# A change to a kernel

A Trainium2 kernel in raw Bass. Each change is traced through the code before it is run; then its result is given, and at the end why.

## The inputs

From the reference program:

~~~python
D_MODEL = 1024
BATCH = 1
SEQ = 512
DEPTH = 1
PLE_DIM = 256
D_MIX = D_MODEL
W_GRP = D_MIX // 4
N_HEADS_GRP = 4
HEAD_DIM = W_GRP // N_HEADS_GRP
GMLP_CHUNK = 128
RGLRU_CONV = 4
RGLRU_C = 8.0
HGRN_CHUNK = 64
POOL_WINDOWS = (2, 4, 8, 16)
D_FF = 2816
FFN_CONV = 3
EPS = 1e-6
COLS_A = 2 * W_GRP
COLS_B = 2 * W_GRP
COLS_C = 4 * W_GRP
COLS_D = W_GRP
OFF_B = COLS_A
OFF_C = OFF_B + COLS_B
OFF_D = OFF_C + COLS_C
D_PROJ = OFF_D + COLS_D
DEPTH_2 = 2
HEAD_DIM_2 = 64
ATTN_Q_HEADS = 8
ATTN_KV_HEADS = 2
ATTN_GROUP = ATTN_Q_HEADS // ATTN_KV_HEADS
ATTN_WIDTH = ATTN_Q_HEADS * HEAD_DIM_2
ATTN_KV_WIDTH = ATTN_KV_HEADS * HEAD_DIM_2
WINDOW = 128
ATTN_BLOCK = 128
RWKV_HEADS = 8
RWKV_WIDTH = RWKV_HEADS * HEAD_DIM_2
DECAY_LORA = 64
ICLR_LORA = 64
GATE_LORA = 128
RWKV_SIZES = (RWKV_WIDTH, RWKV_WIDTH, RWKV_WIDTH, DECAY_LORA, ICLR_LORA, GATE_LORA)
RWKV_COLS = sum(RWKV_SIZES)
RWKV_LN_EPS = 64e-5
RET_HEADS = 8
RET_WIDTH = RET_HEADS * HEAD_DIM_2
RET_CHUNK = 128
def setup_inputs(seed=0):
    out = dict(first_inputs(seed))
    for name, value in second_inputs(seed + 1).items():
        if name != "x":
            out[name + "_2"] = value
    return out
def setup_inputs(seed=0):
    import zlib
    import numpy as np
    out = dict(_drawn_inputs(seed))
    spreads = {}
    factors = {'a_ln_g': 8.0,
     'a_ln_b': 7.787,
     'b_ba': 8.0,
     'b_bx': 8.0,
     'c_norm_g': 5.286,
     'norm2_g': 2.71,
     'norm3_g': 26.327,
     'attn_q_norm_g_2': 8.0,
     'attn_k_norm_g_2': 8.0,
     'attn_sinks_2': 147.906,
     'rwkv_w2_2': 8.0,
     'rwkv_a0_2': 3.614,
     'rwkv_k_k_2': 7.183,
     'rwkv_k_a_2': 5.912,
     'rwkv_lnx_g_2': 6.065,
     'rwkv_lnx_b_2': 5.984,
     'norm2_g_2': 2.706}
    for name, (base, spread) in spreads.items():
        noise = np.random.default_rng([zlib.crc32(name.encode()), seed]).standard_normal(out[name].shape)
        drawn = base * np.exp(spread * noise) if base else spread * noise
        out[name] = jnp.asarray(drawn.astype(out[name].dtype))
    for name, factor in factors.items():
        out[name] = (out[name] * factor).astype(out[name].dtype)
    return out
~~~

## The kernel

This version passes the check below. Parts that the changes do not touch are left out, as marked.

~~~python
from contextlib import ExitStack
import numpy as np
import concourse.bass as bass
from concourse import mybir
F32, F32R, U32 = mybir.dt.float32, mybir.dt.float32r, mybir.dt.uint32
ACT, ALU = mybir.ActivationFunctionType, mybir.AluOpType
AX = mybir.AxisListType
P = 128
T = 512
NT = T // P
D = 1024
DC = D // P
LAYERS = 2
HD = 64
CH = 64
FFC = 2816 // P
PARTS = (8, 8, 6)
EPS = 1e-6
LN_EPS = 64e-5
DECAY = float(np.exp(-0.5))
B1_IN, X_OUT, O_PAIRS, PE_PAIRS = 9, 4, 24, 8
FFN_PAIRS = sum(PARTS) + X_OUT * len(PARTS)
B1_PAIRS = B1_IN + X_OUT + FFN_PAIRS + PE_PAIRS
RW_PAIRS, RET_PAIRS, AT_PAIRS = 7, 8, 3
LAYER_PAIRS = RW_PAIRS + RET_PAIRS + AT_PAIRS + O_PAIRS + X_OUT + FFN_PAIRS
G_N1, G_N2, G_N3, G_FIN, G_L = 0, 1, 2, 3, 4
V_MU, V_W0, V_A0, V_KK, V_KA, V_RK, V_LNG, V_LNB, V_GQ, V_GK, V_SINK = 0, 14, 18, 22, 26, 30, 34, 38, 42, 43, 44
V_N = 52
U_CW, U_CB, U_BA, U_BX, U_LAM, U_CN, U_DS, U_FW, U_FB = 0, 8, 10, 12, 14, 16, 18, 20, 20 + 3 * 2 * FFC
U_N = U_FB + 2 * FFC
def shape_constants():
# ... lines 32 to 37 left out
    c["eps"] = np.tile(np.array([EPS, LN_EPS]), (P, 1))
    half = HD // 2
# ... lines 40 to 53 left out
    row, col = (i % CH)[:, None], np.arange(CH)[None, :]
# ... lines 55 to 58 left out
    lev = [(i[:, None] // (2 * m) == i[None, :] // (2 * m)) & (i[:, None] % (2 * m) < m) & (i[None, :] % (2 * m) >= m)
           for m in (1, 2, 4, 8, 16, 32, 64)]
    c["hgmask"] = np.stack(lev + [np.eye(P, dtype=bool)], 1).astype(np.uint32)
    t = np.arange(T)
    c["reset64"] = np.tile((t % CH != 0) * 1.0, (P, 1))
    c["reset128"] = np.tile((t % P != 0) * 1.0, (P, 1))
# ... lines 65 to 72 left out
KEEP = [("ident", (P,)), ("headones", (P,)), ("ones", (P,)), ("eps", (2,)), ("gains", (9, DC)), ("vec2", (V_N,))]
FIRST = [("hgmask", (8, P)), ("reset128", (T,)), ("invcnt", (2, T)), ("causal", (P,)), ("vec1", (U_N,)),
         ("wa", (2, P)), ("wx", (2, P)), ("dw", (2, P)), ("ws", (4, P)), ("lng", (2 * P,)), ("lnb", (2 * P,)),
         ("bs", (2, P))]
RWKV = [("w2", (4, P)), ("a2", (4, P)), ("g2", (4, P)), ("rwmask", (2 * CH,)), ("lev", (6, CH)),
        ("ident64", (CH,)), ("reset64", (T,))]
RETAT = [("swap", (P,)), ("cos", (T,)), ("sin", (T,)), ("xi", (4, P)), ("dmat", (2, 4, P)), ("zeta", (8,)), ("cdecay", (4,)),
         ("atmask", (NT, 2 * P))]
def build(nc, dram, out):
    ctx = ExitStack()
    with ctx:
        at = [16512]
        def place(name, shape, dt=F32, offset=None):
            n = 4 * int(np.prod(shape))
            if offset is None:
                offset = at[0]
                at[0] += (n + 31) // 32 * 32
            return nc.alloc_sbuf_tensor_at(name, [P, *shape], dt, offset=offset), offset
# ... lines 91 to 99 left out
        K = {}
# ... lines 101 to 112 left out
        KH_LEV, KV_LEV = 2, 4
        def states(n):
            return z[:, 8 + n // 2, (n % 2) * 2 * P:(n % 2 + 1) * 2 * P]
# ... lines 116 to 118 left out
        at[0] = base
# ... lines 120 to 122 left out
        at[0] = base
        for name, shape in RETAT:
            K[name], _ = place(name, shape)
        at[0] = max(end, at[0])
# ... lines 127 to 142 left out
        rw = {}
        for name, shape in (("kk", (T,)), ("sq", (T,)), ("kp", (T,)), ("a", (T,)), ("Lr", (T,)), ("Dl", (T,)), ("eM", (T,)),
                            ("bon", (T,)), ("AR", (NT, 2, P)), ("tokV", (NT, P)), ("tokK", (NT, P)), ("AW", (NT, 2, 2, HD)),
                            ("SCB", (2, NT, 3, CH)), ("SCK", (2, NT, 2, CH)), ("G", (2, NT, CH)), ("X", (2, NT, CH)),
                            ("Y", (2, NT, CH)), ("TL", (2, 2, NT, CH)), ("AU", (2, NT, 2, HD)), ("pc", (NT, 2))):
            if name in ("X", "Y"):
                over = at[0]
                other, size = (("T", (NT, 2, HD)) if name == "X" else ("S", (2 * NT, HD)))
                rw[other], _ = place("rw_" + other, size, offset=over)
            rw[name], _ = place("rw_" + name, shape)
        assert at[0] <= 229376, at[0]
        at[0] = scratch
# ... lines 155 to 162 left out
        at[0] = mixer
# ... lines 164 to 169 left out
        at[0] = mixer
# ... lines 171 to 176 left out
        at[0] = max(end_rt, at[0])
        an["k"], _ = place("an_k", (2, P + T))
        assert at[0] <= 229376, at[0]
        at[0] = mixer
# ... lines 181 to 183 left out
        acc = [ctx.enter_context(nc.psum_tensor(f"acc{s}", [P, T], F32)) for s in range(2)]
        bank = [ctx.enter_context(nc.psum_tensor(f"bank{s}", [P, T], F32)) for s in range(6)]
        def sem(name):
            return ctx.enter_context(nc.semaphore(name))
# ... lines 188 to 205 left out
        s2 = {n: sem("rw_" + n) for n in (
            "z", "lora_in", "wa", "sig", "kks", "L", "exp", "nrm_in", "nrm", "rn", "root", "kh", "ops", "tr", "tok",
            "sc", "scev", "g1", "tl", "y", "yi", "g", "xt", "gev", "w", "wev", "au", "auev", "tq", "tev", "qev", "dd", "y0", "st",
            "yo", "ysb", "ysum", "yc", "ysq", "yvar", "yroot", "gate", "done")}
        s3 = {n: sem("rt_" + n) for n in (
# ... lines 211 to 215 left out
        def bc(ap, n):
            return ap.unsqueeze(2).to_broadcast([ap.shape[0], ap.shape[1], n])
        def mid(ap, n):
            return ap.unsqueeze(1).to_broadcast([ap.shape[0], n, ap.shape[1]])
        def r3(ap, k):
            return ap.rearrange("p (a b) -> p a b", a=k)
        def bits(ap):
            return ap.bitcast(F32)
        def tile_of(t, a, k, n):
            return t[:, a:a + k, bass.ts(n, P)]
        block = ctx.enter_context(nc.Block())
        @block.sync
        def _(sp):
            def load(pairs, names, I0, index=None, from_pair=0):
                def one(i):
                    for s in range(2):
                        src = dram[names[s]] if index is None else dram[names[s]][index]
                        n = src.shape[-1]
                        sp.wait_ge(w_split[s], I0 + i + 1)
                        sp.sem_inc(pe_turn, 1)
                        sp.dma_start(raw[:, s, 0:n], src[i + from_pair, s] if len(src.shape) == 4 else src[i + from_pair]).then_inc(raw_in[s], 16)
                with sp.Fori(0, pairs) as i:
                    one(i)
            for name, _ in KEEP[:-1]:
                sp.dma_start(K[name][:], dram[name]).then_inc(keep_in, 16)
            I = 0
# ... lines 242 to 255 left out
            with sp.Fori(0, LAYERS) as l:
                I = B1_PAIRS + l * LAYER_PAIRS
                sp.dma_start(K["vec2"][:], dram["vec2"][l]).then_inc(layer_in, 16)
                for name, _ in RWKV:
                    sp.dma_start(K[name][:], dram[name][l] if len(dram[name].shape) > 1 + len(dict(RWKV)[name]) else dram[name]).then_inc(layer_in, 16)
                for n, name in ((RW_PAIRS, "w2_rw"), (RET_PAIRS, "w2_ret"), (AT_PAIRS, "w2_at")):
                    load(n, (name, name), I, l); I = I + n
# ... lines 263 to 274 left out
            sp.wait_ge(stored, 16 * DC)
        @block.gpsimd
        def _(pool):
            for s in range(2):
                pool.sem_inc(w_split[s], 1)
            def split_pair(widths, I):
                for s in range(2):
                    n = widths[s] * P
                    pool.wait_ge(raw_in[s], 16 * (I + 1))
                    pool.wait_ge(hi_done[s], I + 1)
                    pool.sem_inc(pool_turn, 1)
                    nc.gpsimd.tensor_scalar(w_hi[:, s, 0:n], raw[:, s, 0:n], 1.0, 0.0, ALU.mult, ALU.add).then_inc(w_half[s], 1)
                    pool.wait_ge(slot_done[s], I + 1)
                    pool.sem_inc(pool_turn, 1)
                    pool.drain()
                    nc.gpsimd.tensor_tensor(w_lo[:, s, 0:n], raw[:, s, 0:n], bits(w_hi[:, s, 0:n]),
                                            ALU.subtract).then_inc(w_split[s], 1)
            def split(pairs, widths, I0):
                with pool.Fori(0, pairs) as i:
                    split_pair(widths, I0 + i)
            def ffn_split(I):
                for n in PARTS:
                    split(n, (DC, DC), I); I = I + n
                    split(X_OUT, (n, n), I); I = I + X_OUT
                return I
            split(B1_IN, (DC, DC), 0)
            tt = nc.gpsimd.tensor_tensor
            pool.wait_ge(s1["free"], 1)
            for j in range(2):
                lj = m1["td"][:, j, 0:T].rearrange("p (n t) -> p n t", n=NT)
                tt(z[:, 8 + j, :].rearrange("p (n t) -> p n t", n=NT), lj[:, :, P - 1:P].to_broadcast([P, NT, P]), lj, ALU.subtract)
            pool.drain()
            pool.sem_inc(s1["ed"], 1)
# ... lines 308 to 314 left out
            A, B = (z[:, s:s + 3, :].rearrange("p (s t) c -> p s (t c)", s=1)[:, 0, 0:2 * (T + 16)].rearrange("p (j c) -> p j c", j=2)
                    for s in (3, 0))
            pool.wait_ge(s1["z"], 9)
            for b in (A, B):
                nc.gpsimd.memset(b[:, :, 0:16], 0.0)
            def kept(dst, src):
                nc.gpsimd.tensor_scalar(dst, src, 1.0, 0.0, ALU.mult, ALU.add)
            def double(dst, src, w, rows, j):
                tt(dst[rows, j, 16:16 + T], src[rows, j, 16:16 + T], src[rows, j, 16 - w:16 - w + T], ALU.add)
            top, low, both = slice(0, HD), slice(HD, P), slice(0, P)
            kept(A[:, :, 16:], z[:, 12:14, :])
            pool.drain()
            double(B, A, 1, both, 0)
            pool.drain()
            double(B, A, 1, both, 1)
            pool.drain()
            kept(A[top, 0, 16:], B[top, 0, 16:])
            pool.drain()
            double(A, B, 2, low, 0)
            pool.drain()
            double(A, B, 2, both, 1)
            pool.drain()
            double(B, A, 4, both, 1)
            pool.drain()
            kept(A[top, 1, 16:], B[top, 1, 16:])
            pool.drain()
            double(A, B, 8, low, 1)
            pool.drain()
            tt(A[:, :, 16:], A[:, :, 16:], K["invcnt"][:], ALU.mult)
            pool.drain()
            tt(z[:, 12:14, :], A[:, :, 16:], z[:, 12:14, :], ALU.subtract)
            pool.drain()
            pool.sem_inc(s1["pool"], 1)
            split(X_OUT, (DC, DC), B1_IN)
            I = ffn_split(B1_IN + X_OUT)
            split(PE_PAIRS, (DC, 2), I)
            with pool.Fori(0, LAYERS) as l:
                I = B1_PAIRS + l * LAYER_PAIRS
                split(RW_PAIRS + 1, (DC, DC), I); I = I + RW_PAIRS
                tl = rw["SCB"][:].rearrange("p h n s t -> p (h n) s t")[:, :, 0, :]
                for j in range(4):
                    split_pair((DC, DC), I + 2 * j + 1)
                    for lev in range(1, 6):
                        if lev == 1:
                            pool.wait_ge(s2["scev"], l * 16 + 4 * j + 2)
                        elif lev > 2:
                            pool.wait_ge(s2["y"], l * 40 + 10 * j + 2 * (lev - 2))
                        pool.sem_inc(pool_turn, 1)
                        nc.gpsimd.tensor_tensor(rw["TL"][:, lev % 2].rearrange("p h n t -> p (h n) t"), tl,
                                                K["lev"][:, lev:lev + 1, :].to_broadcast([P, 8, CH]), ALU.mult)
                        pool.drain()
                        pool.sem_inc(s2["tl"], 1)
                    split_pair((DC, DC), I + 2 * j + 2)
                split(RET_PAIRS - 2 * NT + AT_PAIRS - 1, (DC, DC), I + 2 * NT + 1); I = I + RET_PAIRS + AT_PAIRS
                split(O_PAIRS, (DC, 4), I); I = I + O_PAIRS
                split(X_OUT, (DC, DC), I); I = I + X_OUT
                ffn_split(I)
        @block.tensor
        def _(pe):
            for s in range(2):
                pe.sem_inc(slot_done[s], 1)
                pe.sem_inc(hi_done[s], 1)
            def mm(o, a, b, first, last, shared=False):
                return nc.tensor.matmul(o, a, b, start=first, stop=last, skip_group_check=shared)
            def slot(s, I, a, chunks, early=False):
                hi, lo = a
                if early:
                    pe.wait_ge(w_half[s], I + 1)
                else:
                    pe.wait_ge(w_split[s], I + 2)
                pe.wait_ge(acc_free[s], I + 1)
                pe.sem_inc(pe_turn, 1)
                n = len(chunks)
                for m, v in ((0, hi), (0, lo), (1, hi)):
                    w = (w_hi, w_lo)[m]
                    if early and m == 1:
                        pe.wait_ge(w_split[s], I + 2)
                        pe.sem_inc(pe_turn, 1)
                    for k, c in enumerate(chunks):
                        last = mm(acc[s][:], w[:, s, k * P:(k + 1) * P], v[:, c, :], v is hi and m == 0 and k == 0, m == 1 and k == n - 1)
                    if v is lo:
                        last.then_inc(hi_done[s], 1)
                last.then_inc(slot_done[s], 1)
            def late(s, I, a, chunks, ready, count, order=None):
# ... lines 399 to 402 left out
                for i, k in enumerate(order or range(n)):
                    w, c = slice(k * P, (k + 1) * P), chunks[k]
                    pe.wait_ge(ready, count + i + 1)
                    pe.sem_inc(pe_turn, 1)
# ... lines 407 to 411 left out
            def normed(pairs, I, count, stat):
                late(0, I, xg, full, xg_ready, count)
                stats(stat)
                slot(1, I, xg, full)
                slots(pairs - 1, I + 1, xg, full)
            def three(s, a, k, first, last):
                w = slice(k * P, (k + 1) * P)
                mm(acc[s][:], w_hi[:, s, w], a[0][:, k, :], first, False)
                hi_pass = mm(acc[s][:], w_hi[:, s, w], a[1][:, k, :], False, False)
                return hi_pass, mm(acc[s][:], w_lo[:, s, w], a[0][:, k, :], False, last)
            def hid_slots(I, n, count, ahead=0):
                if not ahead:
                    late(0, I, hid, range(n), hid_ready, count)
                    slot(1, I, hid, range(n))
                else:
                    pe.wait_ge(w_split[0], I + 2)
                    pe.wait_ge(acc_free[0], I + 1)
# ... lines 429 to 444 left out
            def slots(pairs, I0, a, chunks):
                with pe.Fori(0, pairs) as i:
                    for s in range(2):
                        slot(s, I0 + i, a, chunks)
# ... lines 449 to 451 left out
            def stats(count):
                pe.wait_ge(sumsq_ready, count)
                pe.sem_inc(pe_turn, 1)
                mm(bank[5][:], K["ones"][:], sumsq[:], True, True).then_inc(stat_ready, 1)
            def feed_forward(I, hid0, xg0, stat, ahead=0):
                for k, n in enumerate(PARTS):
                    if k == 0:
                        normed(n, I, xg0, stat)
                    else:
                        slots(n, I, xg, full)
                    I = I + n
                    hid_slots(I, n, hid0 + sum(PARTS[:k]), ahead and ahead - n); I = I + X_OUT
                return I
            def head_sums(o, v):
                return mm(o, K["headones"][:], v, True, True)
# ... lines 467 to 470 left out
            def pair(i):
                for s in range(2):
                    slot(s, i, xg, full)
            def transposed(b, src):
                for n in range(NT):
                    for c in range(2):
                        last = nc.tensor.transpose(bank[b + n // 2][:, (2 * (n % 2) + c) * P:(2 * (n % 2) + c + 1) * P],
                                                   src[:, c, n * P:(n + 1) * P], K["ident"][:])
                last.then_inc(s1["vT"], 1)
# ... lines 480 to 506 left out
            for lev in range(8):
                pe.wait_ge(s1["qk"], lev + 1)
                for half in range(2):
                    if count >= 2:
                        pe.wait_ge(s1["scev"], count - 1)
                    elif count == 0:
                        pe.wait_ge(s1["gel"], 1)
                    for p in range(2):
                        for tile in range(2):
                            for j in range(2):
                                sl = slice((2 * half + tile) * P, (2 * half + tile + 1) * P)
                                r = slice(p * HD, (p + 1) * HD)
                                kk, qq = (m1[("tc", "th")[lev % 2]], m1[("tb", "tg")[lev % 2]]) if lev < 7 else (m1["te"], z[:, 6:8, :])
                                last = mm(bank[2 * (count % 2) + p][:, (2 * tile + j) * P:(2 * tile + j + 1) * P],
                                          kk[r, j, sl], qq[r, j, sl], True, True)
# ... lines 522 to 545 left out
            for j in range(2):
                for n in range(1, NT):
                    sl = slice(n * P, (n + 1) * P)
                    mm(bank[4 + j][:, sl], states(n - 1)[:, j * P:(j + 1) * P], z[:, 14 + j, sl], n == 1, False, True)
            pe.wait_ge(s1["scev"], 16)
# ... lines 551 to 567 left out
            I = feed_forward(B1_IN + X_OUT, 0, DC, 2, 10)
# ... lines 569 to 572 left out
                slot(0, I + i, xg, full, early=True)
                slot(1, I + i, em, range(2), early=True)
            stats(4)
            with pe.Fori(0, LAYERS) as l:
                I = B1_PAIRS + l * LAYER_PAIRS
                def after(name, j, k, per):
                    pe.wait_ge(s2[name], l * 4 * per + j * per + k)
                    pe.sem_inc(pe_turn, 1)
                def part(s, I, lo, hi):
                    for k in range(lo, hi):
                        if k == 0:
                            pe.wait_ge(w_half[s], I + 1)
                            pe.sem_inc(pe_turn, 1)
                            pe.wait_ge(acc_free[s], I + 1)
                            pe.sem_inc(pe_turn, 1)
                        if k == 2 * DC:
                            pe.wait_ge(w_split[s], I + 2)
                            pe.sem_inc(pe_turn, 1)
                        w, v, c = (w_hi, w_hi, w_lo)[k // DC], (xg_hi, xg_lo, xg_hi)[k // DC], k % DC
                        last = mm(acc[s][:], w[:, s, c * P:(c + 1) * P], v[:, c, :], k == 0, k == 3 * DC - 1, True)
                        if k == 2 * DC - 1:
                            last.then_inc(hi_done[s], 1)
                        if k == 3 * DC - 1:
                            last.then_inc(slot_done[s], 1)
                both = [(0, 0), (1, 1), (0, 1), (1, 0)]
                half = [slice(0, HD), slice(HD, P)]
                def chunk(n, c):
                    return slice(n * P + c * CH, n * P + (c + 1) * CH)
                def col(n):
                    return slice(n * CH, (n + 1) * CH)
                def lora(j):
                    mm(bank[0][:], K["w2"][:, j, :], z_rw[:, 12, :], True, True)
                    mm(bank[5][:], K["a2"][:, j, :], z_rw[:, 12, :], True, True).then_inc(s2["wa"], 1)
                def sums(j):
                    after("kks", j, 1, 1)
                    after("nrm_in", j, 1, 1)
                    head_sums(bank[0][:], rw["sq"][:])
                    head_sums(bank[1][:], rw["bon"][:]).then_inc(s2["nrm"], 1)
                def mean(j):
                    after("ysb", j, 1, 1)
                    head_sums(bank[2][:], z_rw[:, 4 + j, :]).then_inc(s2["ysum"], 1)
                def variance(j):
                    after("ysq", j, 1, 1)
                    head_sums(bank[3][:], rw["Lr"][:]).then_inc(s2["yvar"], 1)
                    mm(bank[4][:], K["g2"][:, j, :], z_rw[:, 13, :], True, True).then_inc(s2["gate"], 1)
                def rwkv_pair(j):
                    F = I + 2 * j
                    G, X, Y, AU, AW, SCB, SCK = (rw[k] for k in ("G", "X", "Y", "AU", "AW", "SCB", "SCK"))
                    if j > 0:
                        sums(j)
                        mean(j - 1)
                    part(0, F, 0, 24)
                    if j > 0:
                        variance(j - 1)
                    part(1, F, 0, 12)
                    after("kh", j, 1, 1)
                    for n in range(NT):
                        nc.tensor.transpose(bank[0][:, n * P:(n + 1) * P], z_rw[:, 8 + j, n * P:(n + 1) * P], K["ident"][:])
                    for n in range(NT):
                        last = nc.tensor.transpose(bank[5][:, n * P:(n + 1) * P], rw["bon"][:, n * P:(n + 1) * P], K["ident"][:])
                    last.then_inc(s2["tr"], 1)
                    part(1, F, 12, 24)
                    after("ops", j, 1, 1)
                    for n in range(NT):
                        for p, c in both:
                            last = mm(bank[3 + p][half[c], n * P:(n + 1) * P], rw["eM"][half[p], chunk(n, c)],
                                      rw["AR"][half[p], n, :, half[c]], True, True)
                    last.then_inc(s2["sc"], 1)
                    for n in range(NT):
                        nc.tensor.transpose(bank[1][:, n * P:(n + 1) * P], rw["Dl"][:, n * P:(n + 1) * P], K["ident"][:])
                    for n in range(NT):
                        last = nc.tensor.transpose(bank[2][:, n * P:(n + 1) * P], rw["AR"][:, n, 0, :], K["ident"][:])
                    last.then_inc(s2["tr"], 1)
                    after("tok", j, 1, 2)
                    for n in range(NT):
                        for p, c in both:
                            last = mm(bank[(5, 0)[p]][half[c], n * P:(n + 1) * P], rw["kp"][half[p], chunk(n, c)],
                                      rw["AR"][half[p], n, :, half[c]], True, True)
                    last.then_inc(s2["sc"], 1)
                    part(0, F + 1, 0, 6)
                    done_passes = 6
                    def fill(k):
                        nonlocal done_passes
                        lo, hi = done_passes, done_passes + k
                        if lo < 24:
                            part(0, F + 1, lo, min(hi, 24))
                        if hi > 24:
                            part(1, F + 1, max(lo, 24) - 24, hi - 24)
                        done_passes = hi
                    for lev in range(1, 6):
                        after("tl", j, lev, 5)
                        for p in range(2):
                            if lev == 1 and p == 0:
                                after("g1", j, 1, 1)
                            elif lev > 1:
                                after("xt", j, 2 * (lev - 2) + p + 1, 8)
                            if lev == 1 and p == 0:
                                after("tok", j, 2, 2)
                            for n in range(NT):
                                for c in range(2):
                                    last = mm(bank[1 + p][half[c], col(n)], rw["TL"][half[c], lev % 2, p, n, :], X[half[c], p, n, :], True, True)
                            last.then_inc(s2["y"], 1)
                        fill(3)
                        for p in range(2):
                            after("yi", j, 2 * (lev - 1) + p + 1, 10)
                            if lev > 1:
                                after("gev", j, 2 * (lev - 2) + p + 1, 10)
                            for n in range(NT):
                                for c in range(2):
                                    last = mm(bank[3 + p][half[c], col(n)], Y[half[c], p, n, :], G[half[c], p, n, :], True, True)
                            last.then_inc(s2["g"], 1)
                        if lev == 1:
                            after("scev", j, 4, 4)
                            for n in range(NT):
                                for p in range(2):
                                    for c in range(2):
                                        last = mm(bank[5][half[c], n * P + p * HD:n * P + (p + 1) * HD], SCK[half[c], p, n, 0, :],
                                                  rw["tokV"][half[c], n, half[p]], True, True)
                            last.then_inc(s2["w"], 1)
                        elif lev == 2 and j < 3:
                            after("wev", j, 1, 1)
                            lora(j + 1)
                        fill(3)
                    if j < 3:
                        after("sig", j + 1, 1, 1)
                    else:
                        after("wev", j, 1, 1)
                    for p in range(2):
                        after("gev", j, 9 + p, 10)
                        for n in range(NT):
                            for c in range(2):
                                last = mm(bank[p][half[c], n * P:(n + 1) * P], G[half[c], p, n, :],
                                          AW[half[c], n, p].rearrange("p a b -> p (a b)"), True, True)
                        last.then_inc(s2["au"], 1)
                    fill(3)
                    after("auev", j, 2, 2)
                    for n in range(NT):
                        for p, c in both:
                            last = mm(bank[c][half[p], n * P:(n + 1) * P], AU[half[c], p, n, 0, :],
                                      SCB[half[c], p, n, 1:3, :].rearrange("p a b -> p (a b)"), True, True)
                    last.then_inc(s2["tq"], 1)
                    for n in range(NT):
                        for p, c in both:
                            mm(bank[2 + c][half[p], col(n)], SCB[half[c], p, n, 2, :], AU[half[c], p, n, 1, :], n == 0, False, True)
                    for n in range(NT):
                        for p, c in both:
                            last = mm(bank[2 + c][half[p], col(n)], rw["tokK"][half[c], n, half[p]], rw["tokV"][half[c], n, half[p]],
                                      False, True, True)
                    last.then_inc(s2["dd"], 1)
                    for n in range(NT):
                        for p, c in both:
                            mm(bank[4 + c][half[p], col(n)], AU[half[c], p, n, 1, :], SCB[half[c], p, n, 1, :], n == 0, False, True)
                    for n in range(NT):
                        for p, c in both:
                            last = mm(bank[4 + c][half[p], col(n)], rw["tokV"][half[c], n, half[p]], SCK[half[c], p, n, 1, :],
                                      False, False, True)
                    last.then_inc(s2["y0"], 1)
# ... lines 730 to 732 left out
                    for i in range(1, 2 * NT):
                        n, c = i // 2, i % 2
                        after("st", j, i, 7)
                        if i < 2 * NT - 1:
                            for p in range(2):
                                last = mm(bank[2 + c][half[p], col(n)], rw["T"][half[p], n, c, :], rw["S"][half[p], i, :], False, True, True)
                            last.then_inc(s2["dd"], 1)
                        for p in range(2):
                            last = mm(bank[4 + c][half[p], col(n)], rw["S"][half[p], i, :], rw["AR"][half[p], n, 1, half[c]], False, True, True)
                        if i < 2 * NT - 1:
                            fill(1)
# ... lines 744 to 762 left out
                I = I + RW_PAIRS
                for j in range(4):
                    rwkv_pair(j)
                I = I + RET_PAIRS
# ... lines 767 to 781 left out
                I = I + AT_PAIRS
# ... lines 783 to 794 left out
                with pe.Fori(0, NT) as n:
                    it, F = l * NT + n, I + 2 * n
                    def after(name, k, per=1):
                        pe.wait_ge(s3[name], it * per + k)
                        pe.sem_inc(pe_turn, 1)
# ... lines 800 to 811 left out
                    for p in range(2):
                        r = slice(p * HD, (p + 1) * HD)
                        for j in range(4):
                            mm(bank[2 + p][:, j * P:(j + 1) * P], rt["kr"][r, j, :], rt["qr"][r, j, :], True, True)
# ... lines 816 to 821 left out
                    for j in range(4):
                        js = slice(j * P, (j + 1) * P)
                        mm(bank[0][:, js], rt["R"][:, j, :], rt["qx"][:, j, :], j == 0, False, True)
                    for h in range(8):
# ... lines 826 to 828 left out
                    for j in range(4):
                        js = slice(j * P, (j + 1) * P)
                        last = mm(bank[1][:, js], rt["kz"][:, js], rt["vt"][:, js], True, True)
                    last.then_inc(s3["o"], 1)
# ... lines 833 to 836 left out
                I = I + 2 * NT
                pe.wait_ge(s3["rev"], 2 * (l * NT + NT))
                pe.sem_inc(pe_turn, 1)
                with pe.Fori(0, NT) as n:
                    it, F = l * NT + n, I + 2 * n
                    def after(name, k, per=1):
                        pe.wait_ge(s4[name], it * per + k)
                        pe.sem_inc(pe_turn, 1)
                    after("qc", 1)
                    for p in range(2):
                        r = slice(p * HD, (p + 1) * HD)
                        for j in range(4):
                            last = mm(bank[2 * p + j // 2][:, (j % 2) * 2 * P:(j % 2 + 1) * 2 * P], an["q"][r, j, :],
# ... lines 850 to 872 left out
                I = I + 2 * NT
# ... lines 874 to 878 left out
                I = I + DC
# ... lines 880 to 883 left out
        def _(dve):
# ... lines 885 to 887 left out
            def tt(o, a, b, op=ALU.mult):
                return v.tensor_tensor(o, a, b, op)
            def done(s, I):
                dve.wait_ge(slot_done[s], I + 2)
            def splitted(hi, lo, src):
                v.tensor_copy(hi, src)
                dve.drain()
                return tt(lo, src, bits(hi), ALU.subtract)
            def gain_of(g, j):
                return K["gains"][:, g, bass.ds(j, 1)]
            def norm_end(count_root):
                dve.drain()
                dve.sem_inc(sumsq_ready, 1)
                dve.wait_ge(root_ready, count_root)
                dve.sem_inc(dve_turn, 1)
            def add_to_x(I0, rounds=None, final=False):
                def low_half(j):
                    dve.wait_ge(hi_ready, rounds + j + 1)
                    tt(sumsq[:], sumsq[:], bank[2 + j % 2][:], ALU.add)
                    tt(xg_lo[:, j, :], bank[j % 2][:], bits(xg_hi[:, j, :]), ALU.subtract).then_inc(xg_ready, 1)
# ... lines 908 to 922 left out
            def scaled(s, I, dst):
                done(s, I)
                return tt(dst, acc[s][:], rstd[:])
            def hidden(j, gate, val, h=None):
                h = ffn["h"][:] if h is None else h
                tt(h, gate, val)
                dve.drain()
                splitted(hid_hi[:, j, :], hid_lo[:, j, :], h).then_inc(hid_ready, 1)
# ... lines 931 to 945 left out
            def ms(ap, val=0.0):
                return v.memset(ap, val)
# ... lines 948 to 962 left out
            def take(i, dst):
                for s in range(2):
                    scaled(s, i, dst[:, s, :]).then_inc(acc_free[s], 1)
                dve.drain()
                dve.sem_inc(s1["z"], 1)
# ... lines 968 to 970 left out
            vec = K["vec1"]
            def col(k):
                return vec[:, k:k + 1]
            for j in range(2):
# ... lines 975 to 1078 left out
            def decays(lev):
                m, e = 1 << lev, m1[("ta", "tf")[lev % 2]]
                for j in range(2):
                    lj = lf[:, j, :].rearrange("p (b m) -> p b m", m=2 * m)
                    tt(e[:, j, :].rearrange("p (b m) -> p b m", m=2 * m), lj, lj[:, :, m - 1:m].to_broadcast([P, T // (2 * m), 2 * m]), ALU.subtract)
                dve.drain()
                v.scalar_tensor_tensor(e[:], e[:], -1.0, e[:], ALU.mult, ALU.min)
                dve.drain()
                dve.sem_inc(s1["ex"], 1)
            def decayed(lev):
                m, e, k = 1 << lev, m1[("ta", "tf")[lev % 2]], lev % 2
                for second, dst, src in ((1, ("tb", "tg")[k], z[:, 6:8, :]), (0, ("tc", "th")[k], m1["te"][:])):
                    o, a, b = m1[dst][:], e[:], src
                    if lev >= 2:
                        o, a, b = (t.rearrange("p j (b s m) -> p (j b) s m", s=2, m=m)[:, :, second, :] for t in (o, a, b))
                    tt(o, a, b)
                dve.drain()
            def chosen(lev):
                for half in range(2):
                    dve.wait_ge(s1["sc"], 2 * lev + half + 1)
                    for p in range(2):
                        v.copy_predicated(att[:, half, p], mid(K["hgmask"][:, lev, :], 4), r3(bank[2 * half + p][:], 4))
                    dve.drain()
                    dve.sem_inc(s1["scev"], 1)
# ... lines 1103 to 1175 left out
            for k, n in enumerate(PARTS):
# ... lines 1177 to 1180 left out
                with dve.Fori(0, n) as i:
                    c = i + sum(PARTS[:k])
                    for s in range(2):
                        pad, cv = ffn["pad"][:, s, :], bank[s][:]
                        if s == 0:
                            dve.wait_ge(h_act, pre + i) if k else None
                        scaled(s, I + i, pad[:, 2:]).then_inc(acc_free[s], 1)
                        dve.drain()
# ... lines 1189 to 1205 left out
            def embedding_gate(j):
                scaled(0, I + j, ffn["t"][:]).then_inc(acc_free[0], 1)
                dve.drain()
                dve.sem_inc(h_pre, 1)
            def embedding(j):
                dve.wait_ge(h_act, FFC + j + 1)
                done(1, I + j)
                tt(bank[1][:], acc[1][:], ffn["act"][:]).then_inc(acc_free[1], 1)
                dve.drain()
                tt(x[:, j, :], x[:, j, :], bank[1][:], ALU.add)
                dve.drain()
                dve.sem_inc(x_ready, 1)
            def squares(j, count):
                dve.wait_ge(hi_ready, 2 * DC + count)
                tt(sumsq[:], sumsq[:], bank[2 + j % 2][:], ALU.add)
                tt(sumsq_fin, sumsq_fin, bank[4 - 4 * (j % 2)][:], ALU.add)
            def low_half(c, count):
                dve.wait_ge(hi_ready, 2 * DC + count)
                v.scalar_tensor_tensor(xg_lo[:, c, :], x[:, c, :], K["gains"][:, G_L, c:c + 1], bits(xg_hi[:, c, :]),
                                       ALU.mult, ALU.subtract).then_inc(xg_ready, 1)
# ... lines 1226 to 1246 left out
            def pcol(k, n=4):
                return vec2[:, k:k + n]
            with dve.Fori(0, LAYERS) as l:
                I = B1_PAIRS + l * LAYER_PAIRS
# ... lines 1251 to 1259 left out
                def times_fin(c):
                    tt(x[:, c, :], x[:, c, :], rstd_fin)
                def shifted(i, s, j):
                    scaled(s, I + i, hz[:, s, 1:T + 1]).then_inc(acc_free[s], 1)
                    dve.drain()
                    tt(dz, hz[:, s, 0:T], hz[:, s, 1:T + 1], ALU.subtract)
                    dve.drain()
                    v.scalar_tensor_tensor(z_rw[:, j, :], dz, pcol(V_MU + j, 1), hz[:, s, 1:T + 1], ALU.mult, ALU.add)
                    dve.drain()
                def after(name, j, k, per):
                    dve.wait_ge(s2[name], l * 4 * per + j * per + k)
                def say(name, k=1):
                    dve.drain()
                    dve.sem_inc(s2[name], k)
                def in_chunks(ap):
                    return ap.rearrange("p (i t) -> p i t", t=CH)
                kk, sq, kp, ra, Lr, Dl, eM, bon = (rw[k][:] for k in ("kk", "sq", "kp", "a", "Lr", "Dl", "eM", "bon"))
                A_, R_ = rw["AR"][:, :, 0, :], rw["AR"][:, :, 1, :]
# ... lines 1278 to 1299 left out
                def centred(j):
                    after("ysum", j, 1, 1)
                    dve.sem_inc(dve_turn, 1)
                    v.scalar_tensor_tensor(z_rw[:, 4 + j, :], bank[2][:], -1.0 / HD, z_rw[:, 4 + j, :], ALU.mult, ALU.add)
                    say("yc")
# ... lines 1305 to 1317 left out
                def rwkv_pair(j):
                    F = I + 2 * j
                    def take(s, k):
                        scaled(s, F + k, z_rt[:, 4 * j + 2 * k + s, :]).then_inc(acc_free[s], 1)
# ... lines 1322 to 1419 left out
                I = I + RW_PAIRS
# ... lines 1421 to 1423 left out
                I = I + RET_PAIRS
                ms(an["k"][:, :, 0:P])
                def normalise_queries(i):
                    dve.wait_ge(s4["root"], AT_PAIRS * l + i + 1)
                    for c in (2 * i, 2 * i + 1):
                        v.scalar_tensor_tensor(z_at[:, c, :], z_at[:, c, :], pcol(V_GQ, 1), an["rs"][:, c, :], ALU.mult, ALU.mult)
# ... lines 1430 to 1442 left out
                I = I + AT_PAIRS
                def gate(i, first):
                    scaled(0, first + i, ffn["t"][:]).then_inc(acc_free[0], 1)
                    dve.drain()
                    dve.sem_inc(o_gate, 1)
                def branch(i, first, dst):
                    dve.wait_ge(o_sig, l * O_PAIRS + i + 1)
                    done(1, first + i)
                    tt(dst, acc[1][:], ffn["act"][:]).then_inc(acc_free[1], 1)
                    dve.drain()
                O = I
# ... lines 1454 to 1459 left out
                    def after(name, k, per=1):
                        dve.wait_ge(s3[name], it * per + k)
                    def say(name, k=1):
                        dve.drain()
                        dve.sem_inc(s3[name], k)
# ... lines 1465 to 1515 left out
                    def after(name, k, per=1):
                        dve.wait_ge(s4[name], it * per + k)
                    def add_branch(k):
                        j = 2 * n + k
                        branch(DC + j, O, ffn["sq"][:])
                        tt(mixed[:, j, :], mixed[:, j, :], ffn["sq"][:], ALU.add)
                        dve.drain()
                    def say(name, k=1):
                        dve.drain()
                        dve.sem_inc(s4[name], k)
# ... lines 1526 to 1567 left out
                I = I + O_PAIRS
# ... lines 1569 to 1576 left out
        def _(act):
            def fn(o, i, f, **kw):
                return nc.scalar.activation(o, i, f, **kw)
            def rsqrt(o, sums, n, eps=None):
                if eps is None:
                    fn(o, sums, ACT.Ln)
                else:
                    fn(o, sums, ACT.Ln, scale=1.0 / n, bias=K["eps"][:, eps:eps + 1])
                act.drain()
                return fn(o, o, ACT.Exp, scale=-0.5)
            LOG_EXP, EXP_TANH, SIGMOID, SILU, GELU, SQRT = (
                "natural_log_exp_and_others", "exp_and_others", "sigmoid_and_others", "silu_and_others",
                "gelu_apprx_tanh_and_others", "sqrt_and_others")
            def table(name):
                nc.scalar.preload_act_table_set(name)
            def roots(count, load=True):
                if load:
                    table(LOG_EXP)
                act.wait_ge(stat_ready, count)
                act.sem_inc(act_turn, 1)
                rsqrt(rstd[:], bank[5][:], D, 0).then_inc(root_ready, 1)
            def high_halves(added, gain):
                table(LOG_EXP)
                for j in range(DC):
                    act.wait_ge(x_ready, added + j + 1)
                    act.sem_inc(act_turn, 1)
                    g = K["gains"][:, gain, j:j + 1]
                    fn(bank[j % 2][:], x[:, j, :], ACT.Identity, scale=g)
                    fn(xg_hi[:, j, :], x[:, j, :], ACT.Identity, scale=g)
                    fn(bank[2 + j % 2][:], x[:, j, :], ACT.Square).then_inc(hi_ready, 1)
            def gates(n, pre0, f, name, src="t"):
                table(name)
                with act.Fori(0, n) as i:
                    act.wait_ge(h_pre, pre0 + i + 1)
                    act.sem_inc(act_turn, 1)
                    fn(ffn["act"][:], ffn["t"][:] if src == "t" else bank[0][:], f).then_inc(h_act, 1)
            table(LOG_EXP)
            act.wait_ge(keep_in, load_wait * (len(KEEP) - 1))
# ... lines 1615 to 1704 left out
            def finished(j):
                act.wait_ge(x_ready, 2 * DC + j + 1)
                fn(bank[2 + j % 2][:], x[:, j, :], ACT.Square)
                fn(bank[4 - 4 * (j % 2)][:], x[:, j, :], ACT.Square, scale=K["gains"][:, G_FIN, j:j + 1])
                fn(x[:, j, :], x[:, j, :], ACT.Identity, scale=K["gains"][:, G_FIN, j:j + 1]).then_inc(hi_ready, 1)
            def high_half(c):
                fn(xg_hi[:, c, :], x[:, c, :], ACT.Identity, scale=K["gains"][:, G_L, c:c + 1]).then_inc(hi_ready, 1)
# ... lines 1712 to 1727 left out
            with act.Fori(0, LAYERS) as l:
# ... lines 1729 to 1735 left out
                def after(name, j, k, per):
                    act.wait_ge(s2[name], l * 4 * per + j * per + k)
                    act.sem_inc(act_turn, 1)
                def vcol(k):
                    return vec2[:, k:k + 1]
                def sigmoids(j):
                    after("wa", j, 1, 1)
                    fn(rw["kp"][:], bank[0][:], ACT.Sigmoid, bias=vcol(V_W0 + j))
                    fn(rw["a"][:], bank[5][:], ACT.Sigmoid, bias=vcol(V_A0 + j)).then_inc(s2["sig"], 1)
                def keys(j):
                    fn(rw["kk"][:], z_rw[:, 4 + j, :], ACT.Identity, scale=vcol(V_KK + j))
                    fn(rw["sq"][:], z_rw[:, 4 + j, :], ACT.Square, scale=vcol(V_KK + j)).then_inc(s2["kks"], 1)
                def read_out(j):
                    after("yo", j, 1, 1)
                    y = z_rw[:, 4 + j, :].rearrange("p (n c t) -> p n c t", n=NT, c=2)
                    for c in range(2):
                        last = fn(y[:, :, c, :], r3(bank[4 + c][:, 0:T // 2], NT), ACT.Copy)
                    last.then_inc(s2["ysb"], 1)
                def spread(j):
                    after("yc", j, 1, 1)
                    fn(rw["Lr"][:], z_rw[:, 4 + j, :], ACT.Square).then_inc(s2["ysq"], 1)
                    after("yvar", j, 1, 1)
                    rsqrt(rw["Lr"][:], bank[3][:], HD, 1).then_inc(s2["yroot"], 1)
                def rwkv_pair(j):
# ... lines 1760 to 1779 left out
                    for lev in range(1, 6):
                        for p in range(2):
                            if lev < 5:
                                after("xt", j, 2 * (lev - 1) + p + 1, 8)
                            else:
                                after("g", j, 2 * (lev - 1) + p + 1, 10)
                            fn(rw["G"][:, p].rearrange("p n t -> p (n t)"), bank[3 + p][:, 0:T // 2], ACT.Copy).then_inc(s2["gev"], 1)
                        if lev == 1:
                            after("w", j, 1, 1)
# ... lines 1789 to 1811 left out
                def gate_sigmoid(i):
                    act.wait_ge(o_gate, l * O_PAIRS + i + 1)
                    act.sem_inc(act_turn, 1)
                    fn(ffn["act"][:], ffn["t"][:], ACT.Sigmoid).then_inc(o_sig, 1)
                def root_of(count, pairs):
                    act.wait_ge(s4["ss"], AT_PAIRS * l + count)
                    act.sem_inc(act_turn, 1)
                    for o, b in pairs:
                        fn(o, bank[b][:], ACT.Ln, scale=1.0 / HD, bias=K["eps"][:, 0:1])
                    act.drain()
                    for o, b in pairs:
                        last = fn(o, o, ACT.Exp, scale=-0.5)
                    return last
# ... lines 1825 to 1833 left out
                    def after(name, k, per=1):
                        act.wait_ge(s3[name], it * per + k)
                        act.sem_inc(act_turn, 1)
# ... lines 1837 to 1858 left out
                    def after(name, k, per=1):
                        act.wait_ge(s4[name], it * per + k)
                        act.sem_inc(act_turn, 1)
# ... lines 1862 to 1887 left out
def slots(w, order=None):
    k, n = w.shape[0] // P, w.shape[1] // P
    s = w.reshape(k, P, n, P).transpose(2, 1, 0, 3)
    if order is not None:
        s = s[np.asarray(order)]
    return np.ascontiguousarray(s).reshape(-1, 2, P, k * P)
def columns(v):
    return np.ascontiguousarray(v.reshape(-1, P).T)
def per_head(v):
    return np.concatenate([v, v]).reshape(P, 1)
def block_diagonal(w):
    o = np.zeros((P, 2, P), w.dtype)
    for h in range(4):
        p = slice((h % 2) * HD, (h % 2 + 1) * HD)
        o[p, h // 2, p] = w[h]
    return o
# ... lines 1904 to 1915 left out
    both = [c for j in range(FFC) for c in (j, FFC + j)]
    def ffn(name, up, down):
        pairs, at = slots(up, both), 0
        for k, n in enumerate(PARTS):
            d[f"{name}_up{k}"] = np.ascontiguousarray(pairs[at:at + n])
            d[f"{name}_down{k}"] = slots(down[at * P:(at + n) * P])
            at += n
# ... lines 1923 to 1936 left out
    def keep(name, v):
        per_layer.setdefault(name, []).append(v)
# ... lines 1939 to 1941 left out
        def take(order):
            return s[np.asarray(order)].reshape(-1, 2, P, DC * P)
# ... lines 1944 to 1951 left out
        pairs, at = np.stack([gate, up], 1), 0
# ... lines 1953 to 1967 left out
def kernel(**inputs):
    import concourse.bacc as bacc
    from concourse.bass_utils import run_bass_kernel_spmd
    nc = bacc.Bacc("TRN2", target_bir_lowering=False, num_devices=1)
    arrays, dram = {}, {}
    for name, v in lay_out({k: np.asarray(v) for k, v in inputs.items()}).items():
        arrays["in_" + name] = v
        dram[name] = nc.dram_tensor("in_" + name, v.shape, mybir.dt.from_np(v.dtype), kind="ExternalInput").ap()
    out = nc.dram_tensor("out_x", (DC, P, T), F32, kind="ExternalOutput").ap()
    build(nc, dram, out)
    r = run_bass_kernel_spmd(nc, [arrays], core_ids=[0])
    return np.ascontiguousarray(r.results[0]["out_x"].reshape(D, T).T).reshape(1, T, D)
~~~

## The check

Each version is built for the chip and then run in the instruction-level simulator with its race detector on. The run must end, and the outputs must be finite and agree with the reference within bounds. A version can fail by a data race, a semaphore race, a deadlock, NaN or inf, wrong values, a read of memory that it has not written, or a refusal by the build. The simulator fills memory that was never written with NaN and refuses most reads of bytes that still belong to an earlier tile. The race detector takes semaphore waits and drains, with what follows from them, as order. Queue order serves between TensorE's matmuls and transposes, except in the row-tile case below; on another engine it does not order a compute instruction's write after an earlier compute instruction's read, whatever the distance. It also counts as data races, when nothing orders them, two engines on one PSUM bank and 32-partition quadrant, reads included; two matmuls from different row tiles of one tiling mode into one bank and quadrant; and two Pool instructions in which different Q7 cores both read or both write the same 16 partitions, the cores being counted from each operand's start partition. A wait on an engine's compute instruction covers its earlier compute instructions. Most reads of SBUF or PSUM bytes last written under another tensor's name are refused, padding included.

## Change 1, to the kernel above

~~~diff
--- before.py
+++ after.py
@@ -352,6 +352,10 @@
                 I = B1_PAIRS + l * LAYER_PAIRS
                 split(RW_PAIRS + 1, (DC, DC), I); I = I + RW_PAIRS
                 tl = rw["SCB"][:].rearrange("p h n s t -> p (h n) s t")[:, :, 0, :]
+                def level_of(lev, to, frm, heads):
+                    lo, hi = heads
+                    nc.gpsimd.tensor_tensor(rw["TL"][to, lev % 2].rearrange("p h n t -> p (h n) t")[:, lo:hi, :], tl[frm, lo:hi, :],
+                                            K["lev"][frm, lev:lev + 1, :].to_broadcast([to.stop - to.start, hi - lo, CH]), ALU.mult)
                 for j in range(4):
                     split_pair((DC, DC), I + 2 * j + 1)
                     for lev in range(1, 6):
@@ -360,8 +364,14 @@
                         elif lev > 2:
                             pool.wait_ge(s2["y"], l * 40 + 10 * j + 2 * (lev - 2))
                         pool.sem_inc(pool_turn, 1)
-                        nc.gpsimd.tensor_tensor(rw["TL"][:, lev % 2].rearrange("p h n t -> p (h n) t"), tl,
-                                                K["lev"][:, lev:lev + 1, :].to_broadcast([P, 8, CH]), ALU.mult)
+                        if lev % 2:
+                            level_of(lev, slice(0, P), slice(0, P), (0, 8))
+                        else:
+                            level_of(lev, slice(0, P), slice(0, P), (0, 4))
+                            pool.drain()
+                            level_of(lev, slice(0, HD), slice(HD, P), (4, 8))
+                            pool.drain()
+                            level_of(lev, slice(HD, P), slice(0, HD), (4, 8))
                         pool.drain()
                         pool.sem_inc(s2["tl"], 1)
                     split_pair((DC, DC), I + 2 * j + 2)
@@ -600,6 +610,8 @@
                     return slice(n * P + c * CH, n * P + (c + 1) * CH)
                 def col(n):
                     return slice(n * CH, (n + 1) * CH)
+                def at_level(p, c, lev):
+                    return c if p == 0 or lev in (1, 3, 5, 6) else 1 - c
                 def lora(j):
                     mm(bank[0][:], K["w2"][:, j, :], z_rw[:, 12, :], True, True)
                     mm(bank[5][:], K["a2"][:, j, :], z_rw[:, 12, :], True, True).then_inc(s2["wa"], 1)
@@ -670,17 +682,18 @@
                                 after("tok", j, 2, 2)
                             for n in range(NT):
                                 for c in range(2):
-                                    last = mm(bank[1 + p][half[c], col(n)], rw["TL"][half[c], lev % 2, p, n, :], X[half[c], p, n, :], True, True)
+                                    h = half[at_level(p, c, lev)]
+                                    last = mm(bank[1 + p][h, col(n)], rw["TL"][h, lev % 2, p, n, :], X[h, p, n, :], True, True)
                             last.then_inc(s2["y"], 1)
                         fill(3)
-                        for p in range(2):
-                            after("yi", j, 2 * (lev - 1) + p + 1, 10)
-                            if lev > 1:
-                                after("gev", j, 2 * (lev - 2) + p + 1, 10)
-                            for n in range(NT):
-                                for c in range(2):
-                                    last = mm(bank[3 + p][half[c], col(n)], Y[half[c], p, n, :], G[half[c], p, n, :], True, True)
-                            last.then_inc(s2["g"], 1)
+                        after("yi", j, 2 * lev, 10)
+                        if lev > 1:
+                            after("gev", j, 2 * (lev - 1), 10)
+                        for n in range(NT):
+                            for p, c in ((0, 0), (0, 1), (1, 0), (1, 1)):
+                                h, to = half[at_level(p, c, lev)], half[at_level(p, c, lev + 1)]
+                                last = mm(bank[3 + p][to, col(n)], Y[h, p, n, :], G[h, p, n, :], True, True)
+                        last.then_inc(s2["g"], 2)
                         if lev == 1:
                             after("scev", j, 4, 4)
                             for n in range(NT):
~~~

### Trace

1. The diff, in order.
   - Hunk 1 (Pool) adds `level_of(lev, to, frm, heads)`, a `tensor_tensor` from `tl` and `K["lev"]` into `rw["TL"][to, lev % 2]`.
   - Hunk 2 (Pool) keeps one full multiply for odd levels. Even levels become three multiplies with drains: rows 0-4 of (h n) straight, rows 4-8 with the partition halves exchanged.
   - Hunk 3 (PE) adds `at_level(p, c, lev)`: c for p = 0 or lev in 1, 3, 5, 6, otherwise 1 - c.
   - Hunk 4 (PE) makes the `y` matmuls use half `h` in TL, X and banks 1 and 2. The two `g` groups merge into one group over banks 3 and 4, with waits `yi` at 2*lev and `gev` at 2*(lev-1), and one `then_inc(s2["g"], 2)`.

2. Shapes in `level_of`. TL is (2, 2, NT, CH), so `rw["TL"][to, lev % 2]` is [rows, 2, 4, 64] and rearranges to [rows, 8, 64]. Rows 4:8 are the second h, which is p = 1, matching the PE index `TL[h, lev % 2, p, n, :]`. `tl[frm, 4:8, :]` is [64, 4, 64], and the mask broadcasts to `[to.stop - to.start, hi - lo, CH]` = [64, 4, 64]. For the full call it is [128, 8, 64]. All shapes agree. SCB's h step is 4*3*64 and its n step is 3*64, so the merge of h and n stays a single step.

3. Is the crossed Pool operand legal? `level_of(lev, slice(0, HD), slice(HD, P), (4, 8))` reads partitions 64-127 and writes 0-63. Both inputs take `frm`, so they share a start; only the output differs. All operands are in SBUF, so the PSUM ban on GpSimd does not apply. The Trainium skill does not forbid an output start other than the input start on this engine. The check's counting of cores "from each operand's start partition" allows for it.

4. Do Q7 cores collide? In the first crossed call cores 0-3 read partitions 64-127, where cores 4-7 read in the full call before it. In the second, cores 0-3 write 64-127 and read 0-63. The Trainium skill's GPSIMD page warns that consecutive Pool instructions are no barrier between cores. The new code puts `pool.drain()` after the first and second calls, and the existing drain follows the third. Level 1 also ends in a drain before level 2 begins, and level 2 in one before level 3. Each pair is separated, and `pool.sem_inc(s2["tl"], 1)` still comes once per level after the last drain, so five per j as PE counts.

5. Are TL slots overwritten too early? Level 4 reuses slot 0 after `y` at 10*j + 4, both groups of level 2. Level 5 reuses slot 1 after 10*j + 6, both groups of level 3. Level 2 has no wait of its own. For j > 0 slot 0 was last read by level 4 of j-1, and level 1 waits `scev` at 4*j + 2, which follows from `sc` matmuls of j that PE issued later. All three new calls sit behind the same waits.

6. Follow the data for p = 1. At level 1, `at_level` gives c for Y and G, while lev + 1 = 2 gives to = 1 - c. So chunk 0's G lands in the upper half of bank 4 and chunk 1's in the lower. ACT copies `bank[3 + p][:, 0:T // 2]` to `rw["G"][:, p]` on all 128 partitions, keeping that exchange. At level 2, h = 1 - c: TL[h] holds the original half c multiplied by the mask of half c, since both took `frm`. X for that half must be G's transpose within the half; its writer lies in the left-out DVE `rwkv_pair`. The passing matmuls contract TL and X of one half, so X must already be kept per half, and both halves play the same role.

7. The remaining levels. Level 2 writes G to at_level(3) = c, back in place. Level 3 reads c and writes 1 - c. Level 4 reads 1 - c, with TL exchanged because 4 is even, and writes c. Level 5 reads c and writes at_level(6) = c. After it, `au` reads `G[half[c], p, n, :]` with AW of half c, so the layout is restored. The initial G and X at level 1 are in place, and level 1's TL is straight. The arithmetic is unchanged, provided `yi` adds a term equal on both halves; its line is unseen, while `ident64` has shape (CH,) per partition and is a per-half identity by name.

8. Do different row tiles meet in one bank and quadrant? Within a `g` group, bank 3 takes lower from lower and upper from upper. Bank 4, at levels 1 to 4, takes lower from the upper row tile and upper from the lower. Each half has one row tile. At level 5 bank 4 changes to same-half row tiles. The previous writes are level 4's, and PE first waits `gev` at 8, ACT's copy of both level 4 results. At level 1, bank 4 was last written by `sc` from row half 1 with both output halves. The upper half now changes row tile, but PE has waited `tl`, which Pool raises after `scev` 4*j + 2. Different row and column halves are already used by `tq`: `bank[c][half[p]]` from `AU[half[c]...]`. Banks 1 and 2 keep same-half tiles.

9. Do the merged waits lose any? The removed ones were `yi` at 2*lev - 1 and 2*lev, and `gev` at 2*lev - 3 and 2*lev - 2. The kept ones are the higher of each pair, so both heads are covered. At lev 1 there is no `gev` wait, as before.

10. Does the doubled increment miscount? Formerly `g` rose by 1 twice per level, 10 per j; now it rises by 2. A reader waiting at an odd value, such as ACT's `after("g", j, 2 * (lev - 1) + p + 1, 10)` at 9, passes when 10 arrives. PE alone raises it. The semaphore rules require 16 from DMAs and say compute may use 1; they do not forbid 2.

11. Can the later `g` for p = 0 block anything? It now needs `yi` for p = 1. ACT's `gev` loop does not feed the same level's `yi`. PE itself issues both `y` groups before any `g`. The only possible cycle is DVE waiting on `g` for p = 0 before raising `yi` for p = 1. DVE's body is left out, so that order is open, and no printed line requires it.

12. Write after read. ACT overwrites G after `xt`, or after `g` at level 5, both later than the whole merged group. Y's next rewrite follows the next level's `y`, issued by PE after the `g` matmuls, and a wait covers earlier PE instructions. Banks 3 and 4 are read only after `g`, and rewritten after `gev`.

13. Forecast. No printed line yields a fault. The riskiest new access is the crossed Pool write to TL, closed by the added `pool.drain()` calls with the `tl` increment after them. The row-tile change in bank 4 is closed by `after("gev", j, 2 * (lev - 1), 10)`. The residual doubt is DVE's unseen order of `yi` and `xt`. A pass is expected.

Verdict before the run: it passes the check (chance of passing: 80 in 100).

### Result

The version passed the check. It also gave the right result on a Trainium2 chip.

## Why change 1 passed

A near version failed with a data race:

~~~text
RaceCondition: Serialization hazard (Pool instruction with Q7 core 4 reading SBUF partitions 64-79 then Pool instruction with Q7 core 0 reading SBUF partitions 64-79): the earlier instruction is Pool instruction #288 and engine Pool is only synchronized with Pool instructions through #287 when the current instruction issues; two Q7 cores both reading, or both writing, the same 16 SBUF partitions at the same time can corrupt data and hang the Pool engine (seen on trn2 hardware). Make the Pool engine wait for the earlier instruction's completion before it issues the current one.
Earlier instruction:
[cut]
~~~

From that version to this one:

~~~diff
--- before.py
+++ after.py
@@ -369,5 +369,7 @@
                         else:
                             level_of(lev, slice(0, P), slice(0, P), (0, 4))
+                            pool.drain()
                             level_of(lev, slice(0, HD), slice(HD, P), (4, 8))
+                            pool.drain()
                             level_of(lev, slice(HD, P), slice(0, HD), (4, 8))
                         pool.drain()
~~~

The place most likely to break is the run of three Pool multiplies at even levels. In `level_of(lev, slice(0, P), slice(0, P), (0, 4))` operands start at partition 0, so Q7 core 4 reads partitions 64-79. In `level_of(lev, slice(0, HD), slice(HD, P), (4, 8))` the inputs start at 64; cores are counted from the operand's start, so core 0 reads 64-79. The third call turns the halves again: its inputs start at 0 and its output at 64.

The rule comes from the message: two Q7 cores both reading, or both writing, the same 16 partitions need a wait between the two instructions. The Trainium skill's GPSIMD page supports it in part, stating that consecutive Pool instructions are no barrier between cores.

The near version differs only by the two `pool.drain()` lines between the calls. Its message names core 4 and then core 0 reading partitions 64-79, synchronized only through #287 when #288 was needed. The printed part does not name the lines, but the pair is the full call and the first crossed call: of the three calls only the latter has inputs that start at 64. The first added drain removes that pair, and it also separates the full call from the third call, whose core 0 writes 64-79 where the full call's core 4 wrote. The second and third calls read different halves and write different halves, so the second drain removes no clash of this kind (not run alone). The existing `pool.drain()` before `pool.sem_inc(s2["tl"], 1)` covers the level's end.

The trace in hindsight. The forecast was right. Step 4 decided it: it found the shared partitions and named the two added drains. Step 6 guessed the X layout, step 7 took the identity by name, and step 11 left DVE's order of `yi` and `xt` open, all on left-out lines; the pass shows that the values come out and nothing deadlocks. The chip run also gave the right result, with the crossed Pool output and the increment of 2 on `g` in it.

To carry over. When a Pool instruction starts its operands at another partition than its neighbour, map the Q7 cores from each operand's start, and look for a drain or wait between any two instructions in which different cores read, or write, the same 16 partitions.
